# A change to a kernel

A Trainium2 kernel in Tile for eight cores. Each change is traced through the code before it is run; then its result is given, and at the end why.

## The inputs

From the reference program:

~~~python
D_MODEL = 1024
BATCH = 1
SEQ = 256
DEPTH = 1
DN_HEADS = 8
DN_HEAD_DIM = 128
DN_CONV = 4
DN_CHUNK = 64
NSA_HEADS = 8
NSA_KV_HEADS = 2
NSA_HEAD_DIM = 128
NSA_CMP_LEN = 32
NSA_CMP_STRIDE = 16
NSA_CMP_HIDDEN = 256
NSA_SEL_LEN = 64
NSA_SEL_TOPK = 16
NSA_SEL_QBLOCK = 64
NSA_WINDOW = 512
NSA_WIN_QBLOCK = 128
ROPE_THETA = 500000.0
ROPE_DIM = NSA_HEAD_DIM // 4
D_FF = 2816
FFN_CONV = 3
LN_EPS = 1e-5
RMS_EPS = 1e-6
DEEPNORM_ALPHA = (2.0 * DEPTH) ** 0.25
DEEPNORM_BETA = (8.0 * DEPTH) ** -0.25
DN_WIDTH = DN_HEADS * DN_HEAD_DIM
NSA_WIDTH = NSA_HEADS * NSA_HEAD_DIM
NSA_KV_WIDTH = NSA_KV_HEADS * NSA_HEAD_DIM
IN_SIZES = (DN_WIDTH, DN_WIDTH, DN_WIDTH, DN_WIDTH, DN_HEADS, DN_HEADS,
            NSA_WIDTH, NSA_KV_WIDTH, NSA_KV_WIDTH, NSA_KV_WIDTH, NSA_KV_WIDTH,
            NSA_KV_WIDTH, NSA_KV_WIDTH, 3 * NSA_HEADS, D_MODEL, D_MODEL)
D_IN = sum(IN_SIZES)
kernel_name = "hybrid_gdn_nsa_convglu_deepnorm"
~~~

## The kernel

This version passes the check below. Parts that the changes do not touch are left out, as marked.

~~~python
import numpy as np
import ml_dtypes
import concourse.bass as bass
from concourse import mybir
BF = mybir.dt.bfloat16
ET = mybir.EngineType
F32 = mybir.dt.float32
ACT = mybir.ActivationFunctionType
ALU = mybir.AluOpType
AX = mybir.AxisListType
GROUPS = [list(range(8))]
ALPHA = 2.0 ** 0.25
SCALE = 128 ** -0.5
NEG = -1e30
DBG = None
WARM0 = 6
WARM1 = 5
ALL = ("core_a", "core_b", "hbm")
def input_shard_spec():
    return {
        "cmp_k_w1": (None, ALL, None),
        "cmp_v_w1": (None, ALL, None),
# ... lines 23 to 70 left out
def kernel(tc, ins, outs):
    nc = tc.nc
    V, A, P, T, SP = nc.vector, nc.scalar, nc.gpsimd, nc.tensor, nc.sync
    blob, off = _const_blobs()
    cb_d = nc.inline_tensor(blob, name="cblob")
    def dbg(name, ap):
        if DBG is not None:
            DBG(nc, name, ap)
    def mm(out, lhsT, rhs, start=True, stop=True, **k):
        return T.matmul(out, lhsT, rhs, start=start, stop=stop, **k)
    def act(out, in_, f, **k):
        return A.activation(out, in_, f, **k)
    def copy(e, out, in_):
        return A.copy(out, in_) if e is A else e.tensor_copy(out, in_)
    with nc.allow_low_precision(reason="bf16 operands"), nc.allow_non_contiguous_dma(reason="small vectors"), \
# ... lines 86 to 88 left out
        def st(shape, dt=BF, name=None):
            return sp.tile(shape, dt, name=name)
        NB = {"a": 4, "b": 3, "w": 1}
        def ps(name, shape, dt=F32, tag="a"):
            return pp.tile(shape, dt, name=name, tag=tag, bufs=NB[tag])
        A.preload_act_table_set("natural_log_exp_and_others")
        W = ins["w_in"][0].rearrange("(k p) n -> p k n", p=128)
        cb = cp.tile([128, blob.shape[1]], BF, name="cb")
        def C(k):
            a, n = off[k]
            return cb[:, a:a + n]
        xs = st([128, 2, 1024], name="xs")
        A.dma_start(out=cb[:, 0:256], in_=cb_d[:, 0:256])
        A.dma_start(out=xs[:, 0, :], in_=ins["x"][0, 0:128, :])
        A.dma_start(out=xs[:, 1, :], in_=ins["x"][0, 128:256, :])
        wsm = st([128, 8, 40], name="wsm")
        SP.dma_start(out=wsm[:, :, 0:16], in_=W[:, :, 4096:4112])
        pid = SP.partition_id()
        zero = cp.tile([128, 512], BF, name="zero")
        P.memset(zero[:], 0.0)
        ones = cp.tile([128, 128], BF, name="ones")
        V.memset(ones[:], 1.0)
        onesf = cp.tile([128, 128], F32, name="onesf")
        V.memset(onesf[:], 1.0)
        eps = cp.tile([128, 4], F32, name="eps")
# ... lines 114 to 117 left out
        vpid = V.partition_id()
        pwarm = ps("pwarm", [128, 512], tag="w")
        def warm(n, w=512):
            for _ in range(n):
                mm(pwarm[:, 0:w], zero[:, 0:128], zero[:, 0:w])
        warm(WARM0)
        def load_w(name, n, start):
            t = st([128, 8, n], name=name)
            SP.dma_start(out=t[:], in_=W[:, :, start])
            return t
        r4 = st([4, 6, 128], name="r4")
        P.memset(r4[0:4, 3:6, :], 0.0)
        sc2 = st([128, 2], name="sc2")
        wk = load_w("wk", 128, bass.ds(pid * 128 + 1024, 128))
        SP.dma_start(out=r4[:, 0:3, :], in_=ins["dn_conv_w"][0].rearrange("i (s d) -> i s d", s=3)[:, :, bass.ds(pid * 128, 128)])
        SP.dma_start(out=sc2[:, 0:1], in_=ins["dn_a_log"][0:1, 0:1].to_broadcast([128, 1]))
        SP.dma_start(out=sc2[:, 1:2], in_=ins["dn_dt_bias"][0:1, 0:1].to_broadcast([128, 1]))
        SP.dma_start(out=cb[:, 256:], in_=cb_d[:, 256:])
        wq = load_w("wq", 128, bass.ds(pid * 128, 128))
        wv = load_w("wv", 128, bass.ds(pid * 128 + 2048, 128))
        wc = load_w("wc", 512, slice(5136, 5648))
        w1 = st([128, 2, 4, 256], name="w1")
        w2 = st([128, 2, 2, 128], name="w2")
        for i, kk in enumerate(("k", "v")):
            SP.dma_start(out=r4[:, 3 + i, :], in_=ins["cmp_pos_%s" % kk][0])
            SP.dma_start(out=w1[:, i], in_=ins["cmp_%s_w1" % kk][0].rearrange("(j d) h -> d j h", d=128))
        SP.dma_start(out=r4[0:1, 5, :], in_=ins["dn_norm_w"][0:1, :])
        grp = pid // 4
        wnq = load_w("wnq", 128, bass.ds(pid * 128 + 4112, 128))
        wak = st([128, 8, 2, 128], name="wak")
        wav = st([128, 8, 2, 128], name="wav")
        for i in range(2):
            SP.dma_start(out=wak[:, :, i, :], in_=W[:, :, bass.ds(grp * 128 + (5648 + 512 * i), 128)])
        wm = st([128, 8, 2, 128], name="wm")
        wz = st([128, 8, 128], name="wz")
        wbn = st([128, 8, 128], name="wbn")
        wbd = st([128, 8, 128], name="wbd")
        wo = st([128, 1024], name="wo")
        xo = st([128, 256], name="xo")
        fr = st([4, 2, 352], name="fr")
        lnv = st([4, 4, 256], name="lnv")
        wu = st([128, 8, 2, 352], name="wu")
        wd = st([128, 3, 1024], name="wd")
        MT = [(0, 128), (128, 128), (256, 96)]
        def loads_b():
            for i in range(2):
                SP.dma_start(out=wav[:, :, i, :], in_=W[:, :, bass.ds(grp * 128 + (5904 + 512 * i), 128)])
            SP.dma_start(out=wsm[:, :, 16:40], in_=W[:, :, 6672:6696])
            SP.dma_start(out=fr[0:3], in_=ins["ffn_conv_w"][0].rearrange("i (j n) -> i j n", j=2)[:, :, bass.ds(pid * 352, 352)])
            SP.dma_start(out=fr[3:4], in_=ins["ffn_conv_b"][0:1].rearrange("i (j n) -> i j n", j=2)[:, :, bass.ds(pid * 352, 352)])
            for i, kk in enumerate(("k", "v")):
                SP.dma_start(out=w2[:, i], in_=ins["cmp_%s_w2" % kk][0].rearrange("(a h) d -> h a d", h=128))
            SP.dma_start(out=wz[:], in_=W[:, :, bass.ds(pid * 128 + 3072, 128)])
            for i in range(2):
                SP.dma_start(out=wm[:, :, i, :], in_=W[:, :, bass.ds(pid * 128 + (6696 + 1024 * i), 128)])
            SP.dma_start(out=wbn[:], in_=ins["w_branch_nsa"][0].rearrange("(p k) n -> p k n", k=8))
            SP.dma_start(out=wbd[:], in_=ins["w_branch_dn"][0].rearrange("(p k) n -> p k n", k=8))
            SP.dma_start(out=wo[:], in_=ins["w_out"][0])
        def loads_c():
            for i, kk in enumerate(("ln1_g", "ln1_b", "ln2_g", "ln2_b")):
                SP.dma_start(out=lnv[:, i, :], in_=ins[kk][0].rearrange("(r f) -> r f", f=256))
            for c in range(2):
                for r in range(4):
                    p0 = c * 64 + r * 16
                    SP.dma_start(out=xo[p0:p0 + 16, :], in_=ins["x"][0][bass.ds(pid * 16 + c * 128, 16), r * 256:(r + 1) * 256])
            WU = ins["ffn_w_up"][0].rearrange("(k p) n -> p k n", p=128)
            for j in range(2):
                SP.dma_start(out=wu[:, :, j, :], in_=WU[:, :, bass.ds(pid * 352 + j * 2816, 352)])
            WD = ins["ffn_w_down"][0]
            SP.dma_start(out=wd[:, 0:2, :], in_=WD[0:256].rearrange("(m p) n -> p m n", p=128))
            SP.dma_start(out=wd[0:96, 2, :], in_=WD[256:352, :])
        def allgather(dst, src, name, pattern="R p f -> S p R f", **sizes):
            with tc.collective(replica_groups=GROUPS, shared_outs=[dst], sems=1, stream=name) as cc:
                (recv,) = cc.sems
                inc = cc.remote_dma_broadcast_einops(dst, src, remote_sem=recv, repeat=pattern, sizes=sizes or None)
                cc.wait_inc(recv, inc, acquire=[dst])
        def alltoall(dst, src, name, pattern, **sizes):
            with tc.collective(replica_groups=GROUPS, shared_outs=[dst], sems=1, stream=name) as cc:
                (recv,) = cc.sems
                inc = cc.remote_dma_broadcast_einops(dst, src, remote_sem=recv, rearrange=pattern, sizes=sizes or None)
                cc.wait_inc(recv, inc, acquire=[dst])
        ident = C("ident")
        EV = [V, A]
        wsel = st([128, 8, 2], name="wsel")
        V.tensor_copy(wsel[:, :, 0:1], wsm[:, :, bass.ds(vpid, 1)])
        V.tensor_copy(wsel[:, :, 1:2], wsm[:, :, bass.ds(vpid + 8, 1)])
        xT = st([128, 8, 256], name="xT")
        for c in range(2):
            for h in range(2):
                pt = ps("pt", [128, 4, 128], BF)
                for k in range(4):
                    T.transpose(pt[:, k], xs[:, c, (h * 4 + k) * 128:(h * 4 + k + 1) * 128], ident)
                copy(EV[h], xT[:, h * 4:(h + 1) * 4, c * 128:(c + 1) * 128], pt[:])
        Uf = cp.tile([128, 128], F32, name="Uf")
        P.tensor_copy(Uf[:], C("U"))
        identf = cp.tile([128, 128], F32, name="identf")
# ... lines 214 to 218 left out
        def proj(out, w):
            for k in range(8):
                mm(out, w[:, k], xT[:, k, :], start=(k == 0), stop=(k == 7))
        def sigmoid(dst, tmp, src):
            act(tmp, src, ACT.Exp, scale=-1.0)
            act(tmp, tmp, ACT.Ln, bias=eps[0:tmp.shape[0], 3:4])
            act(dst, tmp, ACT.Exp, scale=-1.0)
        cw = st([128, 24], F32, name="cw")
# ... lines 227 to 234 left out
        kn, qn = nrm[:, 1], nrm[:, 0]
        convp = {}
        def conv_a(s, w):
            p1 = ps("p1", [128, 256])
            proj(p1[:], w)
            convp[s] = p1
        def conv_b(s):
            V.tensor_copy(pad[:, s, 3:259], convp[s][:])
        def conv_c(s):
            p2 = ps("p2", [128, 256])
            for i in range(4):
                mm(p2[:], dg[:, s, i], pad[:, s, i:i + 256], start=(i == 0), stop=(i == 3))
            convp[s] = p2
        def conv_d(s):
            sigmoid(sg[:, s], sgt[:, s], convp[s][:])
        def conv_e(s):
            V.tensor_mul(sil[:, s], convp[s][:], sg[:, s])
            if s < 2:
                V.tensor_mul(sq[:, s], sil[:, s], sil[:, s])
        def dgs(s):
            for i in range(4):
                V.tensor_scalar(dg[:, s, i], ident, cw[:, s * 4 + i:s * 4 + i + 1], None, ALU.mult)
        def l2n_a(s):
            p3 = ps("p3", [128, 256])
            mm(p3[:], ones[:], sq[:, s])
            convp[s] = p3
        def l2n_b(s):
            act(rn[:, s], convp[s][:], ACT.Ln, bias=eps[:, 0:1])
            act(rnb[:, s], rn[:, s], ACT.Exp, scale=-0.5, **({"bias": eps[:, 1:2]} if s == 0 else {}))
        def l2n_c(s):
            V.tensor_mul(nrm[:, s], sil[:, s], rnb[:, s])
        pcol = ps("pcol", [128, 2, 2])
        for c in range(2):
            for k in range(8):
                mm(pcol[:, c], xT[:, k, c * 128:(c + 1) * 128], wsel[:, k], start=(k == 0), stop=(k == 7))
        conv_a(1, wk)
        prw = ps("prw", [128, 3, 4], BF)
        for s in range(3):
            T.transpose(prw[:, s], r4[:, s, :], ident[0:4, 0:4])
        V.tensor_copy(cw[:, 0:12], prw[:].rearrange("p a n -> p (a n)"))
        dgs(1)
        sc = st([128, 2], F32, name="sc")
        V.tensor_copy(sc[:, 1:2], sc2[:, 1:2])
        col = st([128, 2, 2], F32, name="col")
        dab = st([128, 2], F32, name="dab")
        V.tensor_scalar(dab[:], pcol[:, :, 1], sc[:, 1:2], None, ALU.add)
        V.tensor_scalar(col[:, :, 0], pcol[:, :, 0], -80.0, None, ALU.max)
        V.scalar_tensor_tensor(col[:, :, 1], dab[:], -1.0, dab[:], ALU.mult, ALU.max)
        conv_b(1)
        act(sc[:, 0:1], sc2[:, 0:1], ACT.Exp)
        lcol = st([128, 2, 2], F32, name="lcol")
        act(lcol[:], col[:], ACT.Exp, scale=-1.0)
        act(lcol[:], lcol[:], ACT.Ln, bias=eps[:, 3:4])
        beta = st([128, 2], F32, name="beta")
        act(beta[:], lcol[:, :, 0], ACT.Exp, scale=-1.0)
        conv_c(1)
        gng = st([128, 2], F32, name="gng")
        V.scalar_tensor_tensor(gng[:], dab[:], 0.0, lcol[:, :, 1], ALU.max, ALU.add)
        V.tensor_scalar(gng[:], gng[:], sc[:, 0:1], None, ALU.mult)
        pgc = ps("pgc", [128, 2])
        mm(pgc[:, 0:1], Uf[:], gng[:, 0:1])
        mm(pgc[:, 1:2], Uf[:], gng[:, 1:2], start=True, stop=False)
        mm(pgc[:, 1:2], onesf[:], gng[:, 0:1], start=False, stop=True)
        conv_d(1)
        gc = st([128, 2, 2], F32, name="gc")
        V.tensor_copy(gc[:, 0, :], pgc[:])
        dgc = st([128, 2, 128], F32, name="dgc")
        for c in range(2):
            V.tensor_scalar(dgc[:, c], identf[:], gc[:, 0, c:c + 1], None, ALU.mult)
        V.scalar_tensor_tensor(gc[:, 1, :], gc[:, 0, :], -1.0, lcol[:, :, 0], ALU.mult, ALU.subtract)
        bb = st([128, 2, 128], BF, name="bb")
        for c in range(2):
            V.tensor_scalar(bb[:, c], ones[:], beta[:, c:c + 1], None, ALU.mult)
        pe2 = ps("pe2", [128, 3, 128], tag="b")
        mm(pe2[:, 0:2].rearrange("p a n -> p (a n)"), onesf[:], dgc[:].rearrange("p a n -> p (a n)"), stop=False)
        mm(pe2[:, 0:2], ident, C("negN").unsqueeze(1).to_broadcast([128, 2, 128]), start=False)
        mm(pe2[:, 2], onesf[:], dgc[:, 0])
        pe1 = ps("pe1", [128, 3, 128], tag="b")
        mm(pe1[:, 0], onesf[:], dgc[:, 0], stop=False)
        mm(pe1[:, 0], ident, C("posT"), start=False)
        mm(pe1[:, 1], onesf[:], dgc[:, 1])
        mm(pe1[:, 2], onesf[:], dgc[:, 1], stop=False)
        mm(pe1[:, 2], ident, C("posT"), start=False)
        conv_e(1)
        l2n_a(1)
        pbr = ps("pbr", [128, 2, 128])
        for c in range(2):
            mm(pbr[:, c], bb[:, c], ident)
        conv_a(0, wq)
        l2n_b(1)
        En = st([128, 3, 128], name="En")
        act(En[:, 0], pe2[:, 0], ACT.Exp, bias=gc[:, 1, 0:1])
        act(En[:, 1:3], pe2[:, 1:3], ACT.Exp, bias=gc[:, 1, 1:2])
        E = st([128, 3, 128], name="E")
        act(E[:, 0:2], pe1[:, 0:2], ACT.Exp, scale=-1.0, bias=gc[:, 0, 0:1])
        act(E[:, 2], pe1[:, 2], ACT.Exp, scale=-1.0, bias=gc[:, 0, 1:2])
        dgs(0)
        l2n_c(1)
        pkk = ps("pkk", [128, 3, 128], tag="b")
        mm(pkk[:, 0], kn[:, 0:128], kn[:, 0:128])
        mm(pkk[:, 1], kn[:, 128:256], kn[:, 128:256])
        mm(pkk[:, 2], kn[:, 128:256], kn[:, 0:128])
        conv_b(0)
        dgs(2)
        m2 = lambda k: C(k).unsqueeze(1).to_broadcast([128, 2, 128])
        ED = st([128, 2, 2, 128], name="ED")
        EO = st([128, 2, 128], name="EO")
        V.tensor_mul(ED[:, 0], En[:, 0:2], m2("m16N"))
        EDt = st([128, 2, 128], name="EDt")
        V.tensor_mul(EDt[:], E[:, 0:3:2], m2("m16T"))
        V.tensor_mul(ED[:, 1], pbr[:], EDt[:])
        P.tensor_tensor(EO[:], En[:, 0:2], m2("offN"), ALU.mult)
        kks = st([128, 3, 128], name="kks")
        A.copy(kks[:], pkk[:])
        D = [st([128, 2, 128], name="D%d" % c) for c in range(2)]
        for c in range(2):
            V.tensor_mul(D[c][:], pkk[:, c].unsqueeze(1).to_broadcast([128, 2, 128]), ED[:, :, c])
        Z0 = st([128, 2, 128], name="Z0")
        for c in range(2):
            P.tensor_tensor(Z0[:, c], ident, D[c][:, 1], ALU.add)
        ON = st([128, 3, 128], name="ON")
        P.tensor_tensor(ON[:, 0:2], kks[:, 0:2], EO[:], ALU.mult)
        L10 = st([128, 128], name="L10")
        conv_c(0)
        S = {}
        def hop(name, n, build, dst=None):
            for c in range(2):
                p = ps(name, [128, n, 128], tag="b")
                build(p, c)
                if dst is None:
                    t = st([128, n, 128], name="%s_%d" % (name, c))
                    S[name, c] = t
                    copy(EV[c], t[:], p[:])
                else:
                    copy(EV[c], dst[:, c], p[:, 0])
        def h_d2(p, c):
            mm(p[:, 0], D[c][:, 1], D[c][:, 0])
            mm(p[:, 1], D[c][:, 0], D[c][:, 1])
        def h_z1(p, c):
# ... lines 374 to 377 left out
            mm(p[:, 2], d[:, 0], d[:, 1])
        def h_z2(p, c):
            z = S["z1", c]
            mm(p[:, 0], ident, z[:, 0], stop=False)
            mm(p[:, 0], z[:, 1], z[:, 0], start=False)
            mm(p[:, 1], z[:, 2], z[:, 1])
        BT = st([128, 2, 128], name="BT")
        def h_z3(p, c):
            z = S["z2", c]
            mm(p[:, 0], ident, z[:, 0], stop=False)
            mm(p[:, 0], z[:, 1], z[:, 0], start=False)
# ... lines 389 to 393 left out
        def h_n2(p, c):
            n = S["n1", c]
            mm(p[:, 0], n[:, 1], n[:, 0])
            mm(p[:, 1], n[:, 0], n[:, 1])
# ... lines 398 to 402 left out
        YT = st([128, 2, 128], name="YT")
# ... lines 404 to 408 left out
        wvm = st([128, 3, 128], name="wvm")
        def v_tok_a():
            pv = ps("pv", [128, 2, 128], BF)
            for c in range(2):
                T.transpose(pv[:, c], sil[:, 2, c * 128:(c + 1) * 128], ident)
            S["pv"] = pv
        def v_tok_b():
            for c in range(2):
                V.tensor_scalar(bv[:, c], S["pv"][:, c], beta[:, c:c + 1], None, ALU.mult)
        def v_tok_c():
            pw = ps("pw", [128, 3, 128])
            for c in range(2):
                mm(pw[:, c], BT[:, c], bv[:, c])
            mm(pw[:, 2], BT[:, 1], L10[:])
            S["pw"] = pw
        def v_tok_d():
            V.tensor_copy(wvm[:], S["pw"][:])
        QK = st([128, 3, 128], name="QK")
        def qk_a():
            pkq = ps("pkq", [128, 3, 128])
            mm(pkq[:, 0:2].rearrange("p a n -> p (a n)"), kn[:, 0:128], qn[:, 0:256])
            mm(pkq[:, 2], kn[:, 128:256], qn[:, 128:256])
            S["pkq"] = pkq
        def qk_b():
            V.tensor_mul(QK[:], S["pkq"][:], E[:])
        vv = st([128, 2, 128], name="vv")
        RT = st([128, 128], name="RT")
        def solve_a():
            p4 = ps("p4", [128, 128], tag="b")
            mm(p4[:], YT[:, 0], wvm[:, 0])
            V.tensor_copy(vv[:, 0], p4[:])
            p5 = ps("p5", [128, 128], tag="b")
            mm(p5[:], wvm[:, 2], YT[:, 1])
            A.copy(RT[:], p5[:])
        def solve_b():
            p6 = ps("p6", [128, 128], tag="b")
            mm(p6[:], YT[:, 1], wvm[:, 1], stop=False)
            mm(p6[:], RT[:], vv[:, 0], start=False)
            V.tensor_copy(vv[:, 1], p6[:])
            po = ps("po", [128, 256], tag="b")
            mm(po[:, 0:128], vv[:, 0], QK[:, 0])
            S["po"] = po
        osq = st([128, 256], name="osq")
        oz = st([128, 256], F32, name="oz")
        orr = st([128, 256], F32, name="orr")
        ydn = st([128, 256], name="ydn")
        zs = st([128, 256], name="zs")
        zt = st([128, 2, 256], F32, name="zt")
        def solve_c():
            po = S["po"]
            mm(po[:, 128:256], vv[:, 0], QK[:, 1], start=True, stop=False)
            mm(po[:, 128:256], vv[:, 1], QK[:, 2], start=False, stop=True)
            act(osq[:], po[:], ACT.Square)
            V.tensor_mul(oz[:], po[:], zs[:])
        def solve_d():
            p7 = ps("p7", [128, 256], tag="b")
            mm(p7[:], ones[:], osq[:])
            act(orr[:], p7[:], ACT.Ln, scale=1.0 / 128, bias=eps[:, 0:1])
            act(orr[:], orr[:], ACT.Exp, scale=-0.5)
            V.tensor_mul(ydn[:], oz[:], orr[:])
            dbg("ydn", ydn[:])
        def zg_a():
            pzz = ps("pzz", [128, 256])
            proj(pzz[:], wz)
            S["pzz"] = pzz
        def zg_b():
            sigmoid(zt[:, 1], zt[:, 0], S["pzz"][:])
        def zg_c():
            V.scalar_tensor_tensor(zs[:], zt[:, 1], cw[:, 20:21], S["pzz"][:], ALU.mult, ALU.mult)
        xsel = st([128, 8, 16, 4], name="xsel")
        blk = st([128, 2, 4, 2, 16], name="blk")
        hsnd = st([128, 128], name="hsnd")
        hrcv = st([128, 8, 128], name="hrcv")
        def cmp_a():
            V.tensor_copy(xsel[:], xT[:].rearrange("p k (n r) -> p k n r", r=16)[:, :, :, bass.ds((vpid % 4) * 4, 4)])
            prw2 = ps("prw2", [128, 3, 4], BF)
            for s in range(3):
                T.transpose(prw2[:, s], r4[:, 3 + s, :], ident[0:4, 0:4])
            V.tensor_copy(cw[:, 12:24], prw2[:].rearrange("p a n -> p (a n)"))
            pc = ps("pc", [128, 4, 64])
            for u in range(4):
                for k in range(8):
                    mm(pc[:, u], wc[:, k, u * 128:(u + 1) * 128], xsel[:, k].rearrange("p n r -> p (n r)"), start=(k == 0), stop=(k == 7))
            S["pc"] = pc
        def cmp_b():
            for i in range(2):
                V.tensor_add(
                    blk[:, i].rearrange("p j g n -> p g n j"),
                    S["pc"][:, 2 * i:2 * i + 2].rearrange("p g (n j) -> p g n j", j=4),
                    cw[:, 12 + 4 * i:16 + 4 * i].unsqueeze(1).unsqueeze(1).to_broadcast([128, 2, 16, 4]))
        def cmp_c():
            ph = ps("ph", [128, 2, 2, 32])
            for i in range(2):
                for a in range(2):
                    for j in range(4):
                        mm(ph[:, i, a], w1[:, i, j, a * 128:(a + 1) * 128], blk[:, i, j].rearrange("p g n -> p (g n)"), start=(j == 0), stop=(j == 3))
            S["ph"] = ph
        def cmp_d():
            V.tensor_copy(hsnd[:], S["ph"][:].rearrange("p a b c -> p (a b c)"))
            allgather(hrcv[:], hsnd[:], "cmp")
            V.tensor_copy(wav[0:1, 0, :, 0], hsnd[0:1, 0:2])
            loads_b()
        hs = st([128, 8, 16], name="hs")
        hst = st([128, 2, 8, 16], F32, name="hst")
# ... lines 513 to 518 left out
        cosc, sinc = C("cos"), C("sin")
        def cmp_e():
            phs = ps("phs", [128, 8, 16])
            hv = hrcv[:].rearrange("p r (q n) -> p r q n", n=16)
            for r in range(8):
                s = 0 if r < 4 else 1
                mm(phs[:, :, 0:15], ident, hv[:, r, :, s:s + 15], start=(r == 0), stop=(r == 7))
            S["phs"] = phs
            sigmoid(hst[:, 1, :, 0:15], hst[:, 0, :, 0:15], phs[:, :, 0:15])
        def cmp_f():
            V.tensor_mul(hs[:, :, 0:15], S["phs"][:, :, 0:15], hst[:, 1, :, 0:15])
            V.tensor_copy(hsg[:, :, 0:15], hs[:].rearrange("p (q g) n -> p q g n", g=2)[:, :, bass.ds(vpid // 4, 1), 0:15].rearrange("p q g n -> p (q g) n"))
            pkc = ps("pkc", [128, 16])
            for a in range(2):
                mm(pkc[:, 0:15], w2[:, 0, a], hsg[:, a, 0:15], start=(a == 0), stop=(a == 1))
            pvc = ps("pvc", [16, 128])
            for a in range(2):
                mm(pvc[0:15], hsg[:, 2 + a, 0:15], w2[:, 1, a], start=(a == 0), stop=(a == 1))
            S["pkc"], S["pvc"] = pkc, pvc
        def cmp_g():
            V.tensor_copy(kcr[:, 0:15], S["pkc"][:, 0:15])
            V.tensor_copy(kc[:, 0:15], S["pkc"][:, 0:15])
            prk = ps("prk", [128, 16])
            mm(prk[:, 0:15], C("rot"), kcr[:, 0:15])
            S["prk"] = prk
            V.tensor_mul(ktm2[:, 0:15], kcr[0:32, 0:15], cosc[0:32, 256:271])
            A.copy(vc[0:15], S["pvc"][0:15])
        def cmp_h():
            V.tensor_mul(ktmp[:, 0:15], S["prk"][0:32, 0:15], sinc[0:32, 256:271])
            V.tensor_add(kc[0:32, 0:15], ktmp[:, 0:15], ktm2[:, 0:15])
# ... lines 549 to 551 left out
        qk = st([128, 3, 256], name="qk")
        vt = st([128, 2, 2, 128], name="vt")
        qr = st([32, 3, 256], name="qr")
        qkc = st([32, 3, 256], name="qkc")
        cos2 = cosc[0:32, 0:256]
        sin2 = sinc[0:32, 0:256]
        def att_gate_a():
            for i in range(3):
                V.tensor_copy(gsel[:, :, i:i + 1], wsm[:, :, bass.ds(vpid + (16 + 8 * i), 1)])
            pgt = ps("pgt", [128, 2, 3])
            for c in range(2):
                for k in range(8):
                    mm(pgt[:, c], xT[:, k, c * 128:(c + 1) * 128], gsel[:, k], start=(k == 0), stop=(k == 7))
            S["pgt"] = pgt
        def att_gate_b():
            sigmoid(gts[:], gtt[:], S["pgt"][:])
        def att_p(i):
            p8 = ps("p8", [128, 256])
            for k in range(8):
                mm(p8[:], wnq[:, k] if i == 0 else wak[:, k, i - 1], xT[:, k, :], start=(k == 0), stop=(k == 7))
            S["p8", i] = p8
        def att_pe(i):
            if i == 0:
                act(qk[:, i], S["p8", i][:], ACT.Copy, scale=SCALE)
            else:
                A.copy(qk[:, i], S["p8", i][:])
        def att_rot():
            prr = ps("prr", [128, 2, 256])
            mm(prr[:], C("rot"), qk[:, 0:2])
            prr2 = ps("prr2", [128, 256])
            mm(prr2[:], C("rot"), qk[:, 2])
            S["prr"], S["prr2"] = prr, prr2
            P.tensor_tensor(qkc[:], qk[0:32], cos2.unsqueeze(1).to_broadcast([32, 3, 256]), ALU.mult)
        def att_rope():
            V.tensor_mul(qr[:, 0:2], S["prr"][0:32], sin2.unsqueeze(1).to_broadcast([32, 2, 256]))
            V.tensor_mul(qr[:, 2], S["prr2"][0:32], sin2)
        def att_rope2():
            V.tensor_add(qk[0:32], qkc[:], qr[:])
        def att_v(c):
            pvt = ps("pvt", [128, 2, 128])
            for k in range(8):
                mm(pvt[:], xT[:, k, c * 128:(c + 1) * 128], wav[:, k], start=(k == 0), stop=(k == 7))
            S["pvt", c] = pvt
        def att_ve(c):
            A.copy(vt[:, c], S["pvt", c][:])
        PT = [st([128, 3, 128], name="PT%d" % l) for l in range(2)]
        mx = st([128, 2, 2], F32, name="mx")
        sm = st([128, 2, 2], F32, name="sm")
        pr = st([128, 2, 2, 256], name="pr")
        def sm_a(l, c):
            nk = 128 * (c + 1)
            psc = ps("psc", [128, 256])
            qT = qk[:, 0, c * 128:(c + 1) * 128]
            if c:
                mm(psc[:, 0:128], qT, qk[:, 1 + l, 0:128])
            mm(psc[:, nk - 128:nk], qT, qk[:, 1 + l, nk - 128:nk], start=True, stop=False)
            mm(psc[:, nk - 128:nk], ident, C("negN"), start=False, stop=True)
            S["psc", l, c] = psc
        def sm_b(l, c):
            nk = 128 * (c + 1)
            V.reduce_max(mx[:, l, c:c + 1], S["psc", l, c][:, 0:nk], axis=AX.X, negate=True)
            act(pr[:, l, c, 0:nk], S["psc", l, c][:, 0:nk], ACT.Exp, bias=mx[:, l, c:c + 1], accum_out=sm[:, l, c:c + 1])
        def sm_c(l, c):
            nk = 128 * (c + 1)
            s_ = sm[:, l, c:c + 1]
            V.reciprocal(s_, s_)
            V.tensor_scalar(pr[:, l, c, 0:nk], pr[:, l, c, 0:nk], s_, gts[:, c, 1 + l:2 + l], ALU.mult, ALU.mult)
            ptt = ps("ptt", [128, 2, 128], BF)
            for b in range(c + 1):
                T.transpose(ptt[:, b], pr[:, l, c, b * 128:(b + 1) * 128], ident)
            S["ptt", l, c] = ptt
        def sm_d(l, c):
            ptt = S["ptt", l, c]
            if c == 0:
                V.tensor_copy(PT[l][:, 0], ptt[:, 0])
            else:
                V.tensor_copy(PT[l][:, 1:3], ptt[:, 0:2])
# ... lines 629 to 633 left out
        ona = st([128, 8, 256], name="ona")
        def csm_a():
            psk = ps("psk", [128, 2, 16])
            for c in range(2):
                mm(psk[:, c, 0:15], qk[:, 0, c * 128:(c + 1) * 128], kc[:, 0:15])
            V.tensor_add(sk[:, :, 0:15], psk[:, :, 0:15], C("cmpm").rearrange("p (c n) -> p c n", c=2)[:, :, 0:15])
            V.reduce_max(mxc[:, 0, :], sk[:, :, 0:15], axis=AX.X, negate=True)
            V.tensor_scalar(mxc[:, 0, :], mxc[:, 0, :], 1e28, None, ALU.min)
            for c in range(2):
                act(pk[:, c, 0:15], sk[:, c, 0:15], ACT.Exp, bias=mxc[:, 0, c:c + 1], accum_out=mxc[:, 1, c:c + 1])
        def csm_b():
            V.tensor_scalar(mxc[:, 1, :], mxc[:, 1, :], 1e-37, None, ALU.max)
            V.reciprocal(mxc[:, 1, :], mxc[:, 1, :])
            for c in range(2):
                V.tensor_scalar(pk[:, c, 0:15], pk[:, c, 0:15], mxc[:, 1, c:c + 1], gts[:, c, 0:1], ALU.mult, ALU.mult)
            ptc = ps("ptc", [16, 2, 128], BF)
            for c in range(2):
                T.transpose(ptc[0:15, c], pk[:, c, 0:15], ident)
            V.tensor_copy(PcT[0:15], ptc[0:15])
        def att_o():
            pot = ps("pot", [128, 256])
            for c in range(2):
                o_ = pot[:, c * 128:(c + 1) * 128]
                for l in range(2):
                    mm(o_, vt[:, 0, l], PT[l][:, c], start=(l == 0), stop=False)
                    if c:
                        mm(o_, vt[:, 1, l], PT[l][:, 2], start=False, stop=False)
                mm(o_, vc[0:15], PcT[0:15, c], start=False, stop=True)
            A.copy(oT[:], pot[:])
            dbg("oT", oT[:])
            allgather(ona[:], oT[:], "nsa", "R (a k) f -> S (R a) k f", k=8)
        tg = st([128, 2, 256], F32, name="tg")
        tgt = st([128, 2, 256], F32, name="tgt")
        def mix_a(i):
            if i == 0:
                S["pg"] = ps("pg", [128, 2, 256])
            for k in range(8):
                mm(S["pg"][:, i], wm[:, k, i], xT[:, k, :], start=(k == 0), stop=(k == 7))
        def mix_b():
            sigmoid(tg[:], tgt[:], S["pg"][:])
        fcw = st([128, 24], F32, name="fcw")
        fdg = st([128, 2, 3, 3, 128], name="fdg")
        def ffn_vec_a():
            pfw = ps("pfw", [128, 6, 4], BF)
            for m, (o, n) in enumerate(MT):
                for j in range(2):
                    T.transpose(pfw[0:n, m * 2 + j], fr[:, j, o:o + n], ident[0:4, 0:4])
            S["pfw"] = pfw
        def ffn_vec_b():
            V.tensor_copy(fcw[:, 0:16], S["pfw"][:, 0:4].rearrange("p a n -> p (a n)"))
            V.tensor_copy(fcw[0:96, 16:24], S["pfw"][0:96, 4:6].rearrange("p a n -> p (a n)"))
            for m, (o, n) in enumerate(MT):
                for j in range(2):
                    for i in range(3):
                        b = m * 8 + j * 4 + i
                        P.tensor_scalar(fdg[0:n, j, m, i], ident[0:n], fcw[0:n, b:b + 1], 0.0, ALU.mult, ALU.add)
        hop("d2", 2, h_d2)
        conv_d(0)
        conv_a(2, wv)
        cmp_a()
        hop("z1", 3, h_z1)
        conv_e(0)
        l2n_a(0)
        conv_b(2)
        cmp_b()
        conv_c(2)
        hop("z2", 2, h_z2)
        l2n_b(0)
        cmp_c()
        V.scalar_tensor_tensor(L10[:], kks[:, 2], -1.0, En[:, 2], ALU.mult, ALU.mult)
        hop("z3", 1, h_z3, BT)
        l2n_c(0)
        cmp_d()
        conv_d(2)
        att_p(0)
        hop("n1", 3, h_n1)
        conv_e(2)
        att_pe(0)
        att_p(1)
        qk_a()
        v_tok_a()
        hop("n2", 2, h_n2)
        v_tok_b()
        att_pe(1)
        att_p(2)
        v_tok_c()
        hop("s1", 2, h_s1)
        v_tok_d()
        att_pe(2)
        hop("yt", 1, h_yt, YT)
        att_rot()
        qk_b()
        zg_a()
        solve_a()
        att_rope()
        zg_b()
        att_v(0)
        solve_b()
        att_rope2()
        zg_c()
        att_v(1)
        solve_c()
        att_ve(0)
        sm_a(0, 0)
        sm_a(0, 1)
        solve_d()
        att_ve(1)
        ydr = st([128, 8, 256], name="ydr")
        allgather(ydr[:], ydn[:], "dn", "R (a k) f -> S (R a) k f", k=8)
        att_gate_a()
        sm_b(0, 0)
        sm_a(1, 0)
        sm_b(0, 1)
        sm_a(1, 1)
        att_gate_b()
        sm_b(1, 0)
        sm_b(1, 1)
        sm_c(0, 0)
        sm_c(0, 1)
        sm_d(0, 0)
        sm_d(0, 1)
        sm_c(1, 0)
        cmp_e()
        sm_c(1, 1)
        sm_d(1, 0)
        sm_d(1, 1)
        cmp_f()
        mix_a(0)
        cmp_g()
        cmp_h()
        mix_a(1)
        csm_a()
        csm_b()
        att_o()
        mix_b()
        ffn_vec_a()
        ffn_vec_b()
        V.tensor_copy(lnv[0:1, 0:4, 0], ydn[0:1, 0:4])
        loads_c()
        pB = ps("pB", [128, 256])
# ... lines 774 to 782 left out
        zp = [st([128, 1024], name="zp%d" % c) for c in range(2)]
        zr = st([128, 8, 256], name="zr")
        for c in range(2):
# ... lines 786 to 788 left out
            for hh in range(2):
                pz_ = ps("pz_", [128, 512])
                mm(pz_[:], yT[:, t], wo[:, hh * 512:(hh + 1) * 512])
                copy(EV[hh], zp[c][:, hh * 512:(hh + 1) * 512], pz_[:])
            alltoall(zr[c * 64:(c + 1) * 64], zp[c][:], "z%d" % c, "R (S q) (r f) -> S (r q) R f", r=4)
        Qf = cp.tile([128, 128], F32, name="Qf")
        V.tensor_copy(Qf[:], C("Q"))
        lnr = st([128, 4, 256], name="lnr")
        for i in range(2):
            pln = ps("pln", [128, 512])
            mm(pln[:], C("selr")[0:4], lnv[:, 2 * i:2 * i + 2].rearrange("p a n -> p (a n)"))
            copy(EV[i], lnr[:, 2 * i:2 * i + 2].rearrange("p a n -> p (a n)"), pln[:])
        def reduce_ln(recv, res, alpha, gi, dst, tag):
            pr_ = ps("pr_" + tag, [128, 256])
            for r in range(8):
# ... lines 804 to 849 left out
        dp = [st([128, 1024], name="dp%d" % c) for c in range(2)]
        dr = st([128, 8, 256], name="dr")
# ... lines 852 to 868 left out
        for c in range(2):
            for hh in range(2):
                copy(EV[hh], dp[c][:, hh * 512:(hh + 1) * 512], pd[c][hh][:])
            alltoall(dr[c * 64:(c + 1) * 64], dp[c][:], "f%d" % c, "R (S q) (r f) -> S (r q) R f", r=4)
        fin = st([128, 256], name="fin")
        reduce_ln(dr, x1[:], ALPHA, 2, fin[:], "2")
        for c in range(2):
            res = st([128, 4, 256], name="res%d" % c)
            allgather(res[:], fin[c * 64:(c + 1) * 64], "o%d" % c, "R (r q) f -> S (R q) r f", r=4)
            SP.dma_start(out=outs[0][0, c * 128:(c + 1) * 128, :], in_=res[:].rearrange("p r f -> p (r f)"))
~~~

## The check

Each version is built for the chip and then run in the instruction-level simulator with its race detector on. The run must end, and the outputs must be finite and agree with the reference within bounds. A version can fail by a data race, a semaphore race, a deadlock, NaN or inf, wrong values, a read of memory that it has not written, or a refusal by the build. The simulator fills memory that was never written with NaN and refuses most reads of bytes that still belong to an earlier tile. Tile gives a tile its slot at its first write; tiles of one tag take their slots in the order in which the code first writes them, while other ready work may be reordered; a deadlock over slots is found when the kernel is built.

## Change 1, to the kernel above

~~~diff
--- before.py
+++ after.py
@@ -132,16 +132,20 @@
         SP.dma_start(out=r4[:, 0:3, :], in_=ins["dn_conv_w"][0].rearrange("i (s d) -> i s d", s=3)[:, :, bass.ds(pid * 128, 128)])
         SP.dma_start(out=sc2[:, 0:1], in_=ins["dn_a_log"][0:1, 0:1].to_broadcast([128, 1]))
         SP.dma_start(out=sc2[:, 1:2], in_=ins["dn_dt_bias"][0:1, 0:1].to_broadcast([128, 1]))
+        wq = load_w("wq", 128, bass.ds(pid * 128, 128))
         SP.dma_start(out=cb[:, 256:], in_=cb_d[:, 256:])
-        wq = load_w("wq", 128, bass.ds(pid * 128, 128))
         wv = load_w("wv", 128, bass.ds(pid * 128 + 2048, 128))
         wc = load_w("wc", 512, slice(5136, 5648))
         w1 = st([128, 2, 4, 256], name="w1")
         w2 = st([128, 2, 2, 128], name="w2")
         for i, kk in enumerate(("k", "v")):
             SP.dma_start(out=r4[:, 3 + i, :], in_=ins["cmp_pos_%s" % kk][0])
+        SP.dma_start(out=r4[0:1, 5, :], in_=ins["dn_norm_w"][0:1, :])
+        fr = st([4, 2, 352], name="fr")
+        SP.dma_start(out=fr[0:3], in_=ins["ffn_conv_w"][0].rearrange("i (j n) -> i j n", j=2)[:, :, bass.ds(pid * 352, 352)])
+        SP.dma_start(out=fr[3:4], in_=ins["ffn_conv_b"][0:1].rearrange("i (j n) -> i j n", j=2)[:, :, bass.ds(pid * 352, 352)])
+        for i, kk in enumerate(("k", "v")):
             SP.dma_start(out=w1[:, i], in_=ins["cmp_%s_w1" % kk][0].rearrange("(j d) h -> d j h", d=128))
-        SP.dma_start(out=r4[0:1, 5, :], in_=ins["dn_norm_w"][0:1, :])
         grp = pid // 4
         wnq = load_w("wnq", 128, bass.ds(pid * 128 + 4112, 128))
         wak = st([128, 8, 2, 128], name="wak")
@@ -154,24 +158,21 @@
         wbd = st([128, 8, 128], name="wbd")
         wo = st([128, 1024], name="wo")
         xo = st([128, 256], name="xo")
-        fr = st([4, 2, 352], name="fr")
         lnv = st([4, 4, 256], name="lnv")
         wu = st([128, 8, 2, 352], name="wu")
         wd = st([128, 3, 1024], name="wd")
         MT = [(0, 128), (128, 128), (256, 96)]
         def loads_b():
+            SP.dma_start(out=wz[:], in_=W[:, :, bass.ds(pid * 128 + 3072, 128)])
+            SP.dma_start(out=wsm[:, :, 16:40], in_=W[:, :, 6672:6696])
             for i in range(2):
                 SP.dma_start(out=wav[:, :, i, :], in_=W[:, :, bass.ds(grp * 128 + (5904 + 512 * i), 128)])
-            SP.dma_start(out=wsm[:, :, 16:40], in_=W[:, :, 6672:6696])
-            SP.dma_start(out=fr[0:3], in_=ins["ffn_conv_w"][0].rearrange("i (j n) -> i j n", j=2)[:, :, bass.ds(pid * 352, 352)])
-            SP.dma_start(out=fr[3:4], in_=ins["ffn_conv_b"][0:1].rearrange("i (j n) -> i j n", j=2)[:, :, bass.ds(pid * 352, 352)])
             for i, kk in enumerate(("k", "v")):
                 SP.dma_start(out=w2[:, i], in_=ins["cmp_%s_w2" % kk][0].rearrange("(a h) d -> h a d", h=128))
-            SP.dma_start(out=wz[:], in_=W[:, :, bass.ds(pid * 128 + 3072, 128)])
             for i in range(2):
                 SP.dma_start(out=wm[:, :, i, :], in_=W[:, :, bass.ds(pid * 128 + (6696 + 1024 * i), 128)])
+            SP.dma_start(out=wbd[:], in_=ins["w_branch_dn"][0].rearrange("(p k) n -> p k n", k=8))
             SP.dma_start(out=wbn[:], in_=ins["w_branch_nsa"][0].rearrange("(p k) n -> p k n", k=8))
-            SP.dma_start(out=wbd[:], in_=ins["w_branch_dn"][0].rearrange("(p k) n -> p k n", k=8))
             SP.dma_start(out=wo[:], in_=ins["w_out"][0])
         def loads_c():
             for i, kk in enumerate(("ln1_g", "ln1_b", "ln2_g", "ln2_b")):
@@ -191,11 +192,13 @@
                 (recv,) = cc.sems
                 inc = cc.remote_dma_broadcast_einops(dst, src, remote_sem=recv, repeat=pattern, sizes=sizes or None)
                 cc.wait_inc(recv, inc, acquire=[dst])
-        def alltoall(dst, src, name, pattern, **sizes):
-            with tc.collective(replica_groups=GROUPS, shared_outs=[dst], sems=1, stream=name) as cc:
+        def exchange(dsts, srcs, name, **kw):
+            with tc.collective(replica_groups=GROUPS, shared_outs=dsts, sems=1, stream=name) as cc:
                 (recv,) = cc.sems
-                inc = cc.remote_dma_broadcast_einops(dst, src, remote_sem=recv, rearrange=pattern, sizes=sizes or None)
-                cc.wait_inc(recv, inc, acquire=[dst])
+                inc = 0
+                for d, s_ in zip(dsts, srcs):
+                    inc += cc.remote_dma_broadcast_einops(d, s_, remote_sem=recv, **kw)
+                cc.wait_inc(recv, inc, acquire=dsts)
         ident = C("ident")
         EV = [V, A]
         wsel = st([128, 8, 2], name="wsel")
@@ -263,16 +266,16 @@
             act(rnb[:, s], rn[:, s], ACT.Exp, scale=-0.5, **({"bias": eps[:, 1:2]} if s == 0 else {}))
         def l2n_c(s):
             V.tensor_mul(nrm[:, s], sil[:, s], rnb[:, s])
+        xsel = st([128, 8, 16, 4], name="xsel")
+        V.tensor_copy(xsel[:], xT[:].rearrange("p k (n r) -> p k n r", r=16)[:, :, :, bass.ds((vpid % 4) * 4, 4)])
         pcol = ps("pcol", [128, 2, 2])
         for c in range(2):
             for k in range(8):
                 mm(pcol[:, c], xT[:, k, c * 128:(c + 1) * 128], wsel[:, k], start=(k == 0), stop=(k == 7))
-        conv_a(1, wk)
         prw = ps("prw", [128, 3, 4], BF)
         for s in range(3):
             T.transpose(prw[:, s], r4[:, s, :], ident[0:4, 0:4])
-        V.tensor_copy(cw[:, 0:12], prw[:].rearrange("p a n -> p (a n)"))
-        dgs(1)
+        conv_a(1, wk)
         sc = st([128, 2], F32, name="sc")
         V.tensor_copy(sc[:, 1:2], sc2[:, 1:2])
         col = st([128, 2, 2], F32, name="col")
@@ -280,6 +283,8 @@
         V.tensor_scalar(dab[:], pcol[:, :, 1], sc[:, 1:2], None, ALU.add)
         V.tensor_scalar(col[:, :, 0], pcol[:, :, 0], -80.0, None, ALU.max)
         V.scalar_tensor_tensor(col[:, :, 1], dab[:], -1.0, dab[:], ALU.mult, ALU.max)
+        V.tensor_copy(cw[:, 0:12], prw[:].rearrange("p a n -> p (a n)"))
+        dgs(1)
         conv_b(1)
         act(sc[:, 0:1], sc2[:, 0:1], ACT.Exp)
         lcol = st([128, 2, 2], F32, name="lcol")
@@ -296,52 +301,47 @@
         mm(pgc[:, 1:2], Uf[:], gng[:, 1:2], start=True, stop=False)
         mm(pgc[:, 1:2], onesf[:], gng[:, 0:1], start=False, stop=True)
         conv_d(1)
-        gc = st([128, 2, 2], F32, name="gc")
+        gc = st([128, 3, 2], F32, name="gc")
         V.tensor_copy(gc[:, 0, :], pgc[:])
         dgc = st([128, 2, 128], F32, name="dgc")
         for c in range(2):
             V.tensor_scalar(dgc[:, c], identf[:], gc[:, 0, c:c + 1], None, ALU.mult)
-        V.scalar_tensor_tensor(gc[:, 1, :], gc[:, 0, :], -1.0, lcol[:, :, 0], ALU.mult, ALU.subtract)
-        bb = st([128, 2, 128], BF, name="bb")
-        for c in range(2):
-            V.tensor_scalar(bb[:, c], ones[:], beta[:, c:c + 1], None, ALU.mult)
-        pe2 = ps("pe2", [128, 3, 128], tag="b")
-        mm(pe2[:, 0:2].rearrange("p a n -> p (a n)"), onesf[:], dgc[:].rearrange("p a n -> p (a n)"), stop=False)
-        mm(pe2[:, 0:2], ident, C("negN").unsqueeze(1).to_broadcast([128, 2, 128]), start=False)
-        mm(pe2[:, 2], onesf[:], dgc[:, 0])
-        pe1 = ps("pe1", [128, 3, 128], tag="b")
-        mm(pe1[:, 0], onesf[:], dgc[:, 0], stop=False)
-        mm(pe1[:, 0], ident, C("posT"), start=False)
-        mm(pe1[:, 1], onesf[:], dgc[:, 1])
-        mm(pe1[:, 2], onesf[:], dgc[:, 1], stop=False)
-        mm(pe1[:, 2], ident, C("posT"), start=False)
+        V.tensor_scalar(gc[:, 2, :], lcol[:, :, 0], -1.0, None, ALU.mult)
+        V.tensor_sub(gc[:, 1, :], gc[:, 2, :], gc[:, 0, :])
+        conv_a(0, wq)
+        pe = ps("pe", [128, 2, 128], tag="b")
+        mm(pe[:], onesf[:], dgc[:])
         conv_e(1)
         l2n_a(1)
-        pbr = ps("pbr", [128, 2, 128])
-        for c in range(2):
-            mm(pbr[:, c], bb[:, c], ident)
-        conv_a(0, wq)
         l2n_b(1)
+        Y = st([128, 2, 2, 128], F32, name="Y")
+        for c in range(2):
+            V.tensor_scalar(Y[:, 0, c], pe[:, c], gc[:, 0, c:c + 1], 0.0, ALU.subtract, ALU.max)
+            V.tensor_scalar(Y[:, 1, c], pe[:, c], gc[:, 0, c:c + 1], 0.0, ALU.subtract, ALU.min)
         En = st([128, 3, 128], name="En")
-        act(En[:, 0], pe2[:, 0], ACT.Exp, bias=gc[:, 1, 0:1])
-        act(En[:, 1:3], pe2[:, 1:3], ACT.Exp, bias=gc[:, 1, 1:2])
         E = st([128, 3, 128], name="E")
-        act(E[:, 0:2], pe1[:, 0:2], ACT.Exp, scale=-1.0, bias=gc[:, 0, 0:1])
-        act(E[:, 2], pe1[:, 2], ACT.Exp, scale=-1.0, bias=gc[:, 0, 1:2])
-        dgs(0)
+        for c in range(2):
+            act(En[:, c], Y[:, 1, c], ACT.Exp, bias=gc[:, 2, c:c + 1])
+        act(E[:, 0:2], Y[:, 0], ACT.Exp, scale=-1.0)
+        act(E[:, 2], pe[:, 1], ACT.Exp, scale=-1.0, bias=gc[:, 0, 0:1])
+        act(En[:, 2], pe[:, 0], ACT.Exp, bias=gc[:, 1, 1:2])
         l2n_c(1)
         pkk = ps("pkk", [128, 3, 128], tag="b")
         mm(pkk[:, 0], kn[:, 0:128], kn[:, 0:128])
         mm(pkk[:, 1], kn[:, 128:256], kn[:, 128:256])
         mm(pkk[:, 2], kn[:, 128:256], kn[:, 0:128])
-        conv_b(0)
-        dgs(2)
+        bb = st([128, 2, 128], BF, name="bb")
+        for c in range(2):
+            V.tensor_scalar(bb[:, c], ones[:], beta[:, c:c + 1], None, ALU.mult)
+        pbr = ps("pbr", [128, 2, 128])
+        for c in range(2):
+            mm(pbr[:, c], bb[:, c], ident)
         m2 = lambda k: C(k).unsqueeze(1).to_broadcast([128, 2, 128])
         ED = st([128, 2, 2, 128], name="ED")
         EO = st([128, 2, 128], name="EO")
         V.tensor_mul(ED[:, 0], En[:, 0:2], m2("m16N"))
         EDt = st([128, 2, 128], name="EDt")
-        V.tensor_mul(EDt[:], E[:, 0:3:2], m2("m16T"))
+        V.tensor_mul(EDt[:], E[:, 0:2], m2("m16T"))
         V.tensor_mul(ED[:, 1], pbr[:], EDt[:])
         P.tensor_tensor(EO[:], En[:, 0:2], m2("offN"), ALU.mult)
         kks = st([128, 3, 128], name="kks")
@@ -355,7 +355,6 @@
         ON = st([128, 3, 128], name="ON")
         P.tensor_tensor(ON[:, 0:2], kks[:, 0:2], EO[:], ALU.mult)
         L10 = st([128, 128], name="L10")
-        conv_c(0)
         S = {}
         def hop(name, n, build, dst=None):
             for c in range(2):
@@ -424,13 +423,17 @@
         def v_tok_d():
             V.tensor_copy(wvm[:], S["pw"][:])
         QK = st([128, 3, 128], name="QK")
+        EU = st([128, 2, 128], name="EU")
+        P.tensor_tensor(EU[:], E[:, 0:2], m2("U"), ALU.mult)
         def qk_a():
             pkq = ps("pkq", [128, 3, 128])
-            mm(pkq[:, 0:2].rearrange("p a n -> p (a n)"), kn[:, 0:128], qn[:, 0:256])
-            mm(pkq[:, 2], kn[:, 128:256], qn[:, 128:256])
+            mm(pkq[:, 0], kn[:, 0:128], qn[:, 0:128])
+            mm(pkq[:, 1], kn[:, 128:256], qn[:, 128:256])
+            mm(pkq[:, 2], kn[:, 0:128], qn[:, 128:256])
             S["pkq"] = pkq
         def qk_b():
-            V.tensor_mul(QK[:], S["pkq"][:], E[:])
+            V.tensor_mul(QK[:, 0:2], S["pkq"][:, 0:2], EU[:])
+            V.tensor_mul(QK[:, 2], S["pkq"][:, 2], E[:, 2])
         vv = st([128, 2, 128], name="vv")
         RT = st([128, 128], name="RT")
         def solve_a():
@@ -456,8 +459,8 @@
         zt = st([128, 2, 256], F32, name="zt")
         def solve_c():
             po = S["po"]
-            mm(po[:, 128:256], vv[:, 0], QK[:, 1], start=True, stop=False)
-            mm(po[:, 128:256], vv[:, 1], QK[:, 2], start=False, stop=True)
+            mm(po[:, 128:256], vv[:, 0], QK[:, 2], start=True, stop=False)
+            mm(po[:, 128:256], vv[:, 1], QK[:, 1], start=False, stop=True)
             act(osq[:], po[:], ACT.Square)
             V.tensor_mul(oz[:], po[:], zs[:])
         def solve_d():
@@ -475,12 +478,10 @@
             sigmoid(zt[:, 1], zt[:, 0], S["pzz"][:])
         def zg_c():
             V.scalar_tensor_tensor(zs[:], zt[:, 1], cw[:, 20:21], S["pzz"][:], ALU.mult, ALU.mult)
-        xsel = st([128, 8, 16, 4], name="xsel")
         blk = st([128, 2, 4, 2, 16], name="blk")
         hsnd = st([128, 128], name="hsnd")
         hrcv = st([128, 8, 128], name="hrcv")
         def cmp_a():
-            V.tensor_copy(xsel[:], xT[:].rearrange("p k (n r) -> p k n r", r=16)[:, :, :, bass.ds((vpid % 4) * 4, 4)])
             prw2 = ps("prw2", [128, 3, 4], BF)
             for s in range(3):
                 T.transpose(prw2[:, s], r4[:, 3 + s, :], ident[0:4, 0:4])
@@ -506,7 +507,7 @@
         def cmp_d():
             V.tensor_copy(hsnd[:], S["ph"][:].rearrange("p a b c -> p (a b c)"))
             allgather(hrcv[:], hsnd[:], "cmp")
-            V.tensor_copy(wav[0:1, 0, :, 0], hsnd[0:1, 0:2])
+            V.tensor_copy(wz[0:1, 0, 0:2], hsnd[0:1, 0:2])
             loads_b()
         hs = st([128, 8, 16], name="hs")
         hst = st([128, 2, 8, 16], F32, name="hst")
@@ -581,7 +582,7 @@
             prr2 = ps("prr2", [128, 256])
             mm(prr2[:], C("rot"), qk[:, 2])
             S["prr"], S["prr2"] = prr, prr2
-            P.tensor_tensor(qkc[:], qk[0:32], cos2.unsqueeze(1).to_broadcast([32, 3, 256]), ALU.mult)
+            V.tensor_tensor(qkc[:], qk[0:32], cos2.unsqueeze(1).to_broadcast([32, 3, 256]), ALU.mult)
         def att_rope():
             V.tensor_mul(qr[:, 0:2], S["prr"][0:32], sin2.unsqueeze(1).to_broadcast([32, 2, 256]))
             V.tensor_mul(qr[:, 2], S["prr2"][0:32], sin2)
@@ -600,7 +601,7 @@
         pr = st([128, 2, 2, 256], name="pr")
         def sm_a(l, c):
             nk = 128 * (c + 1)
-            psc = ps("psc", [128, 256])
+            psc = ps("psc", [128, 256], tag="b")
             qT = qk[:, 0, c * 128:(c + 1) * 128]
             if c:
                 mm(psc[:, 0:128], qT, qk[:, 1 + l, 0:128])
@@ -687,87 +688,91 @@
                     for i in range(3):
                         b = m * 8 + j * 4 + i
                         P.tensor_scalar(fdg[0:n, j, m, i], ident[0:n], fcw[0:n, b:b + 1], 0.0, ALU.mult, ALU.add)
+        dgs(0)
+        conv_b(0)
+        conv_c(0)
+        cmp_a()
         hop("d2", 2, h_d2)
         conv_d(0)
-        conv_a(2, wv)
-        cmp_a()
+        cmp_b()
+        cmp_c()
         hop("z1", 3, h_z1)
+        cmp_d()
         conv_e(0)
         l2n_a(0)
+        conv_a(2, wv)
+        dgs(2)
+        hop("z2", 2, h_z2)
+        V.scalar_tensor_tensor(L10[:], kks[:, 2], -1.0, En[:, 2], ALU.mult, ALU.mult)
         conv_b(2)
-        cmp_b()
         conv_c(2)
-        hop("z2", 2, h_z2)
-        l2n_b(0)
-        cmp_c()
-        V.scalar_tensor_tensor(L10[:], kks[:, 2], -1.0, En[:, 2], ALU.mult, ALU.mult)
+        ffn_vec_a()
         hop("z3", 1, h_z3, BT)
-        l2n_c(0)
-        cmp_d()
+        ffn_vec_b()
         conv_d(2)
         att_p(0)
         hop("n1", 3, h_n1)
         conv_e(2)
         att_pe(0)
+        l2n_b(0)
+        v_tok_a()
         att_p(1)
-        qk_a()
-        v_tok_a()
         hop("n2", 2, h_n2)
         v_tok_b()
+        l2n_c(0)
         att_pe(1)
-        att_p(2)
         v_tok_c()
+        qk_a()
         hop("s1", 2, h_s1)
         v_tok_d()
-        att_pe(2)
+        att_p(2)
         hop("yt", 1, h_yt, YT)
-        att_rot()
         qk_b()
         zg_a()
         solve_a()
+        att_pe(2)
+        zg_b()
+        cmp_e()
+        solve_b()
+        att_rot()
+        zg_c()
+        solve_c()
         att_rope()
-        zg_b()
-        att_v(0)
-        solve_b()
         att_rope2()
-        zg_c()
-        att_v(1)
-        solve_c()
-        att_ve(0)
+        att_gate_a()
+        solve_d()
+        ydr = st([128, 8, 256], name="ydr")
+        allgather(ydr[:], ydn[:], "dn", "R (a k) f -> S (R a) k f", k=8)
+        att_gate_b()
         sm_a(0, 0)
         sm_a(0, 1)
-        solve_d()
-        att_ve(1)
-        ydr = st([128, 8, 256], name="ydr")
-        allgather(ydr[:], ydn[:], "dn", "R (a k) f -> S (R a) k f", k=8)
-        att_gate_a()
+        sm_a(1, 0)
         sm_b(0, 0)
-        sm_a(1, 0)
         sm_b(0, 1)
-        sm_a(1, 1)
-        att_gate_b()
         sm_b(1, 0)
-        sm_b(1, 1)
+        att_v(0)
         sm_c(0, 0)
         sm_c(0, 1)
+        sm_a(1, 1)
+        sm_b(1, 1)
         sm_d(0, 0)
         sm_d(0, 1)
         sm_c(1, 0)
-        cmp_e()
+        att_ve(0)
+        att_v(1)
         sm_c(1, 1)
         sm_d(1, 0)
         sm_d(1, 1)
         cmp_f()
+        att_ve(1)
         mix_a(0)
         cmp_g()
         cmp_h()
+        csm_a()
         mix_a(1)
-        csm_a()
         csm_b()
         att_o()
         mix_b()
-        ffn_vec_a()
-        ffn_vec_b()
         V.tensor_copy(lnv[0:1, 0:4, 0], ydn[0:1, 0:4])
         loads_c()
         pB = ps("pB", [128, 256])
@@ -790,7 +795,7 @@
                 pz_ = ps("pz_", [128, 512])
                 mm(pz_[:], yT[:, t], wo[:, hh * 512:(hh + 1) * 512])
                 copy(EV[hh], zp[c][:, hh * 512:(hh + 1) * 512], pz_[:])
-            alltoall(zr[c * 64:(c + 1) * 64], zp[c][:], "z%d" % c, "R (S q) (r f) -> S (r q) R f", r=4)
+        exchange([zr[0:64], zr[64:128]], [zp[0][:], zp[1][:]], "z", rearrange="R (S q) (r f) -> S (r q) R f", sizes={"r": 4})
         Qf = cp.tile([128, 128], F32, name="Qf")
         V.tensor_copy(Qf[:], C("Q"))
         lnr = st([128, 4, 256], name="lnr")
@@ -869,10 +874,10 @@
         for c in range(2):
             for hh in range(2):
                 copy(EV[hh], dp[c][:, hh * 512:(hh + 1) * 512], pd[c][hh][:])
-            alltoall(dr[c * 64:(c + 1) * 64], dp[c][:], "f%d" % c, "R (S q) (r f) -> S (r q) R f", r=4)
+        exchange([dr[0:64], dr[64:128]], [dp[0][:], dp[1][:]], "f", rearrange="R (S q) (r f) -> S (r q) R f", sizes={"r": 4})
         fin = st([128, 256], name="fin")
         reduce_ln(dr, x1[:], ALPHA, 2, fin[:], "2")
-        for c in range(2):
-            res = st([128, 4, 256], name="res%d" % c)
-            allgather(res[:], fin[c * 64:(c + 1) * 64], "o%d" % c, "R (r q) f -> S (R q) r f", r=4)
-            SP.dma_start(out=outs[0][0, c * 128:(c + 1) * 128, :], in_=res[:].rearrange("p r f -> p (r f)"))
+        res = [st([128, 4, 256], name="res%d" % c) for c in range(2)]
+        exchange([res[0][:], res[1][:]], [fin[0:64], fin[64:128]], "o", repeat="R (r q) f -> S (R q) r f", sizes={"r": 4})
+        for c in range(2):
+            (SP if c == 0 else A).dma_start(out=outs[0][0, c * 128:(c + 1) * 128, :], in_=res[c][:].rearrange("p r f -> p (r f)"))
~~~

### Trace

**Step 1. Hunks in order.**
- Loads: `wq` is issued before `cb[:, 256:]`. The `r4` norm row and `fr` move ahead of `w1`, and `fr` is allocated earlier.
- `loads_b`: `wz` and `wsm[:, :, 16:40]` lead, the `fr` loads are gone, and `wbd` precedes `wbn`.
- `alltoall` becomes `exchange`: several destinations, one semaphore, one summed wait.
- `xsel` moves out of `cmp_a`. `prw` is written before `conv_a(1, wk)`, and the `cw` copy and `dgs(1)` come later.
- `gc` grows to `[128, 3, 2]`. `pe1`/`pe2` (tag "b") become one `pe`, and `Y` is new (2 KiB per partition). `bb`/`pbr` come later.
- `EDt` reads `E[:, 0:2]`. `EU` is new. `pkq`, `QK` and `solve_c` are re-indexed.
- The `cmp_d` gate writes `wz` instead of `wav`. `qkc` moves to VectorE. `psc` moves to tag "b".
- The call list is reordered. The "z", "f" and "o" collectives are merged, and one output DMA is issued from `A`.

**Step 2. Is each early load in place before its reader?** `fr` is now filled at `fr[0:3]` and `fr[3:4]`, all four partitions, before `ffn_vec_a()`. `r4[:, 3:6]` is memset, then rows 3, 4 and 5 are loaded before `cmp_a`. The names bind before use: `grp` is not needed by `fr`, `pid` exists, and `MT` precedes the calls. `cb[:, 256:]` lands later, but its DMA is still written ahead of any reader in the text, so Tile adds the wait.

**Step 3. Does the new gate hold together?** `V.tensor_copy(wz[0:1, 0, 0:2], hsnd[0:1, 0:2])` is `[1, 2]` to `[1, 2]`. The first DMA of `loads_b` then overwrites all of `wz`, a tracked write-after-write. `zg_a` reads `wz` well after `cmp_d`, so it sees weights and not the two gate values. `wav`, `wsm[16:40]` and `w2` are read in `att_v`, `att_gate_a` and `cmp_f`, all after `cmp_d()` in the list.

**Step 4. Is the decay algebra the same?** `mm(pe[:], onesf[:], dgc[:])` gives `pe[p,c,n] = gc_c[n]`, since `dgc` is diagonal. `gc` rises with n, because `gng` is nonnegative.
- `En[:, c]` is exp(min(gc[n]−gc[p], 0) − l[p]). For n ≤ p it equals the old value. For n > p it is beta instead of 0.
- `E[:, c]` is exp(−max(gc[n]−gc[p], 0)). It equals the old value for n ≥ p and is 1 for n < p.
- `gc[:, 1] = gc[:, 2] − gc[:, 0]` is −l − gc, as before. `En[:, 2]` takes `pe[:, 0]` with `gc[:, 1, 1:2]`, matching the old `pe2[:, 2]`.
- `E[:, 2]` takes `pe[:, 1]` with bias `gc[:, 0, 0:1]`, the old index 1. Its exponent is at most 0, because chunk 1 of `pgc` adds chunk 0's total.

No exponent here is positive beyond rounding, so no overflow arises.

**Step 5. Who zeroes the halves that negN and posT zeroed?** For QK, `EU = E * U`. `Uf` drives the cumulative sum through `mm(pgc, Uf, gng)`, so U[k,n] is 1 for k ≤ n, exactly the half kept. For `ED` and `EO` the masks are `m16N`, `m16T` and `offN`. Their contents are in `_const_blobs`, which is left out. The old `negN` also masks the causal scores, so it kept the diagonal. The nilpotent recursion needs a zero diagonal, so `m16N` already had to carry at least part of the structure. Whether all three are triangular is not printed; this stays a residual doubt.

**Step 6. Are the QK indices consistent?** New `pkq` slots: 0 is k0·q0, 1 is k1·q1, 2 is k0·q1. `qk_b` multiplies 0 and 1 by `EU` and 2 by the cross factor `E[:, 2]`. `solve_b` uses `vv0, QK[0]`; `solve_c` uses `vv0, QK[2]` then `vv1, QK[1]`. This is the right pairing. `EDt` formerly took indices 0 and 2, the two chunks; these are now 0 and 1. The three `pkq` groups in one bank run one after another on disjoint columns, each complete in one matmul, so clearing `has_written` loses nothing.

**Step 7. Tag "a", four slots.** After the four `pt` tiles, the order is pcol, prw, p1(1), p2(1), pgc, p1(0), p3(1), pbr, p2(0), prw2, pc, ph, p3(0), p1(2), p2(2), pfw, p8(0). At `p8(0)`, `p3(0)` still awaits `l2n_b(0)`, which is written later and behind `att_pe(0)` on ScalarE. Does that close a cycle? `l2n_b(0)` needs only `p3(0)`, so it is ready work and may go ahead; moreover `p1(2)` and `pfw` are already releasable.

Later, `phs` from `cmp_e` lives until `cmp_f`. At `prr2` the live set is pzz, phs, prr, prr2: four. At `sm_c(0, 1)` it is phs, pvt0, ptt, ptt: four. At `sm_c(1, 1)` it is phs, ptt(1,0), pvt1, ptt(1,1): four. By data, the last read of `phs` needs only `hrcv` and its sigmoid, not any later tile. No cycle results.

**Step 8. Tag "b", three slots.** pe, pkk, the hops, p4, p5, p6, po, p7, then psc. `sm_a(0,0)`, `(0,1)` and `(1,0)` fill three slots. `sm_a(1,1)` takes the one that `sm_b(0,0)` frees, and `sm_b(0,0)` depends on no later psc. `[128, 256]` F32 is 1 KiB, inside one bank. `po` is read in `solve_c`, ahead of psc.

**Step 9. Do the `convp` entries get overwritten early?** `convp[0]` is p1 until `conv_b(0)`, p2 until `conv_e(0)`, then p3 until `l2n_b(0)`. `convp[2]` passes through a, b, c, d, e in order, with `dgs(2)` before `conv_c(2)`. `dgs(1)` precedes `conv_c(1)`. `l2n_c(0)` precedes `qk_a`, `conv_e(2)` precedes `v_tok_a`, and `L10` is written before `v_tok_c`.

**Step 10. Operand legality.** The moved `qkc` op reads `qk[0:32]` and `cos2`, both starting at partition 0. The Trainium skill's page on VectorE describes a hang only for two SBUF inputs starting in different quadrants; these share one. `Y` reads a single PSUM tensor plus a pointer scalar. `EU` on GpSimd touches only SBUF. The output DMA from `A` is plain, and the DMA page allows that from ACT.

**Step 11. Can the merged wait pass early?** `inc` starts at 0 and sums both calls, and `cc.wait_inc(recv, inc, acquire=dsts)` waits once for the total. The DMA page warns that two transfers sharing a semaphore can satisfy a wait for only one of them. Here no partial wait exists, and the full sum requires every increment. `zp[0]` and `zp[1]` are both written before `exchange`; likewise `dp`. The halves `zr[0:64]` and `zr[64:128]` are disjoint. For "o", `res` names and patterns match the former calls. Whether the builder objects to two views of one tile in `shared_outs` is not printed.

**Step 12. Space.** Growth is about 2.5 KiB (`Y`, `EU`, `gc`). The full total cannot be formed with lines left out.

**Step 13. Weighing.** No printed line gives a fault. The riskiest new access is the unmasked half of `E`, closed for QK by `P.tensor_tensor(EU[:], E[:, 0:2], m2("U"), ALU.mult)`. The merged waits are closed by the summed `inc`. The remaining doubt is over the unseen masks and the builder's view of `exchange`. The forecast is that the version passes.

Verdict before the run: it passes the check (chance of passing: 81 in 100).

### Result

The version passed the check.

## Why change 1 passed

A near version deadlocked:

~~~text
concourse.bass_interp.DeadlockException: Deadlock detected!
Tile psc_797 (needed by I-798, InstMatmult from kernel.py::80) is waiting for a slot of tag 'a' of pool 'pp' (bufs=4); all of that tag's slots are held by phs_698, ptt_790, ptt_794, pvt_779.
If the tiles on a line above must be live at the same time, raise bufs= for their tag or give some of them another tag.
Core 0, ins I-799, InstMatmult from kernel.py::80 deadlocked waiting for instruction I-798, InstMatmult from kernel.py::80 to start in instruction I-799
Core 0, ins I-800, InstMatmult from kernel.py::80 deadlocked waiting for instruction I-798, InstMatmult from kernel.py::80 to start in instruction I-800
[cut]
~~~

From that version to this one:

~~~diff
--- before.py
+++ after.py
@@ -602,5 +602,5 @@
         def sm_a(l, c):
             nk = 128 * (c + 1)
-            psc = ps("psc", [128, 256])
+            psc = ps("psc", [128, 256], tag="b")
             qT = qk[:, 0, c * 128:(c + 1) * 128]
             if c:
~~~

The deciding place is tag "a" (four slots) around `sm_a(1, 1)`. `phs` is held from `cmp_e()` until `cmp_f()`. Just before `sm_a(1, 1)` the list writes `att_v(0)`, `sm_c(0, 0)` and `sm_c(0, 1)`, so `phs`, one `pvt` and two `ptt` fill all four slots. Their releases, `sm_d(0, 0)`, `sm_d(0, 1)` and `att_ve(0)`, are written after `sm_b(1, 1)`.

The line that keeps it right is `psc = ps("psc", [128, 256], tag="b")`. In tag "b" (three slots) the fourth `psc` takes a slot that the earlier `sm_b(0, 0)` releases.

The near version differs only there. Its message names those holders: `psc_797` waits on `phs_698, ptt_790, ptt_794, pvt_779`. This must be the `psc` of `sm_a(1, 1)`, because the other three are written before `att_v(0)`.

The cycle is likely closed by in-order engines: `sm_b(1, 1)` needs `psc_797`, and the VectorE copies of `sm_d` and the ScalarE copy of `att_ve(0)` stand behind it.

The rule, from the message and the code: tiles of a tag live at once must fit `bufs`, and, where the engines keep the written order, releases must not stand behind work that needs the tile that waits.

On a chip. No chip run of this version is shown, and a pass in the simulator leaves that open.

The trace in hindsight. The forecast was right. Steps 7 and 8 decide it: four "a" tiles at `sm_c(0, 1)`, and the fourth `psc` in tag "b" on the slot that `sm_b(0,0)` frees. Those counts hold, but step 13 ranked the unmasked `E` as riskiest instead.

Step 7 leaned on "it is ready work and may go ahead". The near run shows that later releases need not overtake; the case is safe without it, since only `p3(0)` and `p2(2)` are live when `p8(0)` is written.

Step 11 is false in "waits once for the total": `cc.wait_inc` executes nothing, and later accesses of the `acquire` buffers wait for the sum.

Step 5 rested on `_const_blobs`, and step 11 left the builder's view of `shared_outs` open; the pass settles both for this check.

To carry over. When calls are reordered around a long-lived PSUM tile, count the live tiles of each tag at every first write, and check that a release of that tag is written before the tile that needs the slot.
